# A change to a kernel

A Trainium2 kernel in raw Bass. Each change is traced through the code before it is run; then its result is given, and at the end why.

## The inputs

From the reference program:

~~~python
D_MODEL = 2048
BATCH = 1
SEQ = 256
DEPTH = 1
GRID_W = 64
CTX_LEN = 256
D_MIX = D_MODEL
D_ATTN = D_MIX // 2
D_RWKV = D_MIX - D_ATTN
HEAD_DIM = 64
N_HEADS_A = D_ATTN // HEAD_DIM
N_KV_HEADS = 4
GQA_GROUP = N_HEADS_A // N_KV_HEADS
WINDOW = 128
BLOCK = 128
BAND = BLOCK + 2 * WINDOW
ROPE_BASE = 10000.0
RWKV_HEAD = 64
N_HEADS_R = D_RWKV // RWKV_HEAD
D_DECAY_LORA = max(32, int(round(1.8 * D_RWKV ** 0.5 / 32)) * 32)
D_AAA_LORA = max(32, int(round(1.8 * D_RWKV ** 0.5 / 32)) * 32)
D_GATE_LORA = max(32, int(round(0.6 * D_RWKV ** 0.8 / 32)) * 32)
D_FF = -(-(8 * D_MODEL) // (3 * 256)) * 256
NORM_EPS = 1e-6
LNX_EPS = 64e-5
MASK_VALUE = -1e30
ATTN_SPLITS = (D_ATTN, N_KV_HEADS * HEAD_DIM, N_KV_HEADS * HEAD_DIM)
RWKV_SPLITS = (D_RWKV, D_RWKV, D_RWKV, D_DECAY_LORA, D_DECAY_LORA, D_AAA_LORA, D_AAA_LORA, D_GATE_LORA)
D_IN_ATTN = sum(ATTN_SPLITS)
D_IN_RWKV = sum(RWKV_SPLITS)
D_IN = D_IN_ATTN + D_IN_RWKV
F32 = jnp.float32
DEPTH_2 = 2
def setup_inputs(seed=0):
    out = dict(first_inputs(seed))
    for name, value in second_inputs(seed + 1).items():
        if name != "x":
            out[name + "_2"] = value
    return out
def setup_inputs(seed=0):
    import zlib
    import numpy as np
    out = dict(_drawn_inputs(seed))
    spreads = {}
    factors = {'attn_sink': 8.0,
     'k_a': 4.019,
     'lnx_g': 7.203,
     'lnx_b': 8.0,
     'norm_b_2': 8.0,
     'mem_norm_g_2': 8.0,
     'kv_norm_g_2': 8.0,
     'final_norm_g_2': 2.727}
    for name, (base, spread) in spreads.items():
        noise = np.random.default_rng([zlib.crc32(name.encode()), seed]).standard_normal(out[name].shape)
        drawn = base * np.exp(spread * noise) if base else spread * noise
        out[name] = jnp.asarray(drawn.astype(out[name].dtype))
    for name, factor in factors.items():
        out[name] = (out[name] * factor).astype(out[name].dtype)
    return out
~~~

## The kernel

This version passes the check below. Parts that the changes do not touch are left out, as marked.

~~~python
import itertools
from collections import Counter
from contextlib import ExitStack
import numpy as np
import concourse.bass as bass
from concourse import mybir
F32 = mybir.dt.float32
F32R = mybir.dt.float32r
ALU = mybir.AluOpType
ACT = mybir.ActivationFunctionType
AX = mybir.AxisListType
MUL, ADD, SUB, MAX = ALU.mult, ALU.add, ALU.subtract, ALU.max
T = 256
# ... lines 14 to 55 left out
    for kg, before in enumerate(BESIDE_NORM):
# ... lines 57 to 121 left out
def rest(g):
# ... lines 123 to 153 left out
        self.key, self.banks, self.wide, self.n = key, banks, wide, None
# ... lines 155 to 157 left out
class Program:
# ... lines 159 to 161 left out
        self.A, self.io, self.out, self.sems, self.table = mem.__getitem__, io, out, sems, table
# ... lines 163 to 165 left out
        self.ps = self.A("ps")
        self.names()
    def sig(self, name, key, by=1):
        self.count[name] += by
        if self.live:
            assert self.table[name, key] == self.count[name], (name, key)
        else:
            assert (name, key) not in self.table, (name, key)
            self.table[name, key] = self.count[name]
        return self.sems[name]
    def wait_ge(self, name, key):
        if not self.live:
            return
        v = self.table[name, key]
        if v > self.seen.get(name, 0):
            self.seen[name] = v
            self.e.wait_ge(self.sems[name], v)
    def own(self):
# ... lines 184 to 202 left out
    def pair(self, b):
        return self.ps[:, b:b + 2, :].rearrange("p b n -> p (b n)")
    def cst(self, name, n):
        o = COLS[name]
        return self.cs[:, o:o + n]
    def names(self):
        A = self.A
        self.cs = A("const")
        self.ident, self.ones, self.blk = self.cst("ident", 128), self.cst("ones", 128), self.cst("blk", 128)
# ... lines 212 to 230 left out
        self.wdad = wk[:, 6144:7168].rearrange("p (c n) -> p c n", c=2)
# ... lines 232 to 239 left out
        self.parts = [wk[:, 7168 + 256 * i:7424 + 256 * i] for i in range(2)]
        self.sink = self.cst("sink", 16)
        self.yT = self.mix[:, 8:16, :]
        self.rwc = A("rwc")
        self.joint = {n: A(n).rearrange("p (x c n) -> p x c n", x=2, c=8) for n in
                      ("T1", "R", "U", "Z")}
        for n in ("lw", "t", "u", "Pinv"):
            self.joint[n] = A(n).rearrange("p (c x n) -> p x c n", c=8, x=2)
        self.PP = A("PP").rearrange("p (x c n) -> p x c n", x=2, c=8)
        self.sets = []
        for p in range(2):
            q = {n: A(n + str(p)).rearrange("p (x c n) -> p x c n", x=2, c=8) for n in
                 ("ar", "AKA", "Xt", "X", "BT")}
            for n in ("btok", "ktok", "vtok"):
                q[n] = A(n + str(p)).rearrange("p (c s n) -> p c s n", c=8, s=2)
# ... lines 255 to 260 stand in the diff
        self.wide = [A("ob")[:, i, :] for i in range(2)]
        self.w2 = [wk[:, 512 * i:512 * i + 512].rearrange("p (c n) -> p c n", c=2) for i in range(10)]
        self.gate_sum = wk[:, 5120:5632].rearrange("p (c n) -> p c n", c=2)
# ... lines 264 to 273 left out
        modulation, memory = self.ada_all(), self.memory_kv()
# ... lines 275 to 358 left out
        before = None
# ... lines 360 to 415 left out
        at = T * (R % 2) if R >= 10 else 0
# ... lines 417 to 433 left out
        for b, at in enumerate(job.banks):
# ... lines 435 to 437 left out
        for at, kg in enumerate(kgs):
# ... lines 439 to 460 left out
    def dense(self):
        self.ada_active = True
        last = []
# ... lines 464 to 478 left out
    def nothing(self, *a):
# ... lines 480 to 483 left out
    ev_shift2 = ev_kA = ev_vA = ev_q = rotate_q = ev_r = ev_gd = ev_mem = ev_x = glu_gate = swiglu = nothing
    reload_x = reload_x2 = begin_retention = begin_dilated = end = nothing
# ... lines 486 to 488 left out
    def take(self):
        self.pairs_taken += 1
        return 2 * (self.pairs_taken % 2)
# ... lines 492 to 497 stand in the diff
    def prepare(self, n):
        self.pre_lw(n, self.take())
        yield
        self.pre_ab(n, self.take())
        yield
        self.pre_decay(n, self.take())
        yield
        self.pre_kd(n)
        yield
        self.pre_kh(n)
        yield
        self.pre_v(n, self.take())
        yield
        self.pre_k(n, self.take())
# ... lines 512 to 530 stand in the diff
        k = self.take()
        self.adv_av(n, k)
        yield
        self.adv_r(n, k)
        yield
        self.adv_u(n, self.take())
# ... lines 537 to 616 left out
    bonus_begin = bonus_a = bonus_k = bonus_v = nothing
    def key_norms(self):
        yield from range(10)
    def key_scales(self):
        yield from range(8)
    def out_mean(self, p):
# ... lines 623 to 629 stand in the diff
        self.m2 += 1
        return m, self.then_rotate(self.gemm(name, nt, range(4), self.halved(kind, acts), "v2" if finish[:3] == "rot" else "v",
                                             lambda j: self.finish(finish, j, m)))
    def then_rotate(self, g):
        for i, _ in enumerate(g):
# ... lines 635 to 666 left out
        for tiles, after in groups:
# ... lines 668 to 677 left out
        before = None
        for tiles, after in groups:
# ... lines 680 to 757 left out
def fc(ap):
    return ap.rearrange("p (c n) -> p c n", c=8)
# ... lines 760 to 766 left out
HALF = (slice(0, 64), slice(64, 128))
class Tensor(Program):
# ... lines 769 to 914 left out
    def key_norms(self):
# ... lines 916 to 919 left out
        for c in range(8):
            self.wait_ge("kk_s", ("sq", c))
# ... lines 922 to 926 left out
    def key_scales(self):
        squares = self.A("sq")
        for c in range(8):
            self.bank(c % 2, "kk_v", ("kk", c))
            self.wait_ge("kk_s", ("wide", c))
# ... lines 932 to 935 left out
    def bonus_a(self, c, k):
        aup = self.A("aup")
# ... lines 938 to 943 left out
    def bonus_v(self, c, k):
# ... lines 945 to 953 left out
        self.e.matmul(self.ps[:, k + 1, 0:256], self.blk, self.rk[:, c % 4, :], start=True, stop=True).then_inc(self.sig("out_mm", (c, "rk")), 1)
    def two_banks(self, k, name, key):
        self.bank(k, name, key)
        self.bank(k + 1, name, key)
        return self.ps[:, k:k + 2, :].rearrange("p x (c n) -> p x c n", c=8)
    def pre_lw(self, n, k):
        wup, wd = self.A("wup"), self.A("lora")[:, 0, 64 * n:64 * n + 64]
        self.wait_ge("kk_s", "lora")
        self.wait_ge("ld_rwkv", 3)
        self.two_banks(k, "pre_v", (n, "lw1"))
        for j in range(2):
            for h in HALF:
# ... lines 966 to 985 stand in the diff
                for d, h in enumerate(HALF):
                    m = self.e.matmul(o[h, s, c, :], lhs(r, s, d, c), rhs(r, s, d, c), start=True, stop=True)
        m.then_inc(self.sig(name, key), 1)
    def turned(self, k, src, key):
        for c in range(8):
            at = 128 * (c % 4)
            m = self.e.transpose(self.ps[:, k + c // 4, at:at + 128], src[:, 128 * c:128 * c + 128], self.ident)
        m.then_inc(self.sig("pre_mm", key), 1)
    def pre_v(self, n, k):
        for c in range(4):
            self.wait_ge("ev_v", (("w_v", c, 0), 1))
        self.wait_ge("pre_s", (n, "vb"))
        self.two_banks(k, "pre_s", (n, "vt"))
        self.turned(k, self.A("lw"), (n, "v"))
    def pre_k(self, n, k):
        self.two_banks(k, "pre_s", (n, "kt"))
        self.wait_ge("pre_v", (n, "kh"))
        self.turned(k, self.A("t"), (n, "k"))
    def pre_b(self, n, k):
        self.two_banks(k, "pre_s", (n, "btok"))
        self.wait_ge("pre_v", (n, "bh"))
        self.turned(k, self.A("u"), (n, "b"))
    def pre_bt(self, n, k):
        bh, ar = self.joint["u"], self.sets[n % 2]["ar"]
        o = self.two_banks(k, "pre_v", (n, "BT"))
        self.wait_ge("pre_v", (n, "ar1"))
        self.by_feature(o, lambda r, s, d, c: bh[r, d, c, :], lambda r, s, d, c: ar[r, d, c, :], "pre_mm", (n, "bt"))
    def pre_x(self, n, k):
        bh, ar = self.joint["u"], self.sets[n % 2]["ar"]
        o = self.two_banks(k, "pre_v", (n, "X1"))
        self.by_feature(o, lambda r, s, d, c: ar[r, d, c, :], lambda r, s, d, c: bh[r, d, c, :], "pre_mm", (n, "x"))
    def pre_ak(self, n, k):
# ... lines 1018 to 1037 stand in the diff
                    m = self.e.matmul(o[r, d, a, :], q["BT"][h, s, 2 * a + t, :], q["X"][h, s, 2 * a + t, :], start=True, stop=True)
        m.then_inc(self.sig("inv_mm", (n, lv, s, "T1")), 1)
    def inv_x(self, n, lv, s):
        q, T1, o = self.sets[n % 2], self.joint["T1"], self.x_bank(s).rearrange("p t (a n) -> p t a n", a=4)
        self.wait_ge("inv_v", (n, lv, s, "T1"))
        for a in range(4):
            for t, r in enumerate(HALF):
                for d, h in enumerate(HALF):
# ... lines 1046 to 1056 left out
            at = 128 * (a % 2)
            m = self.e.transpose(o[:, a // 2, at:at + 128], X[:, 128 * a:128 * a + 128], self.ident)
        m.then_inc(self.sig("inv_mm", (n, lv, s, "Xt")), 1)
# ... lines 1060 to 1066 stand in the diff
                for d, h in enumerate(HALF):
                    m = self.e.matmul(o[HALF[c % 2], d, 4 * s + c // 2, :], q["AKA"][h, s, c, :], q["vtok"][h, c, s, :],
                                      start=s == 0 and c < 2, stop=n == 0, skip_group_check=True)
        if n == 0:
            m.then_inc(self.sig("adv_mm", (n, "R")), 1)
    def adv_r(self, n, k):
        q, Z, o = self.sets[n % 2], self.joint["Z"], self.r_out
# ... lines 1074 to 1086 left out
    def adv_u(self, n, k):
        q, R = self.sets[n % 2], self.joint["R"]
# ... lines 1089 to 1097 left out
        m.then_inc(self.sig("adv_mm", (n, "U")), 1)
# ... lines 1099 to 1110 left out
    def solved(self, h, s, c):
        return self.joint["U"][h, c % 2, 4 * s + c // 2, :]
    def adv_z(self, n, k):
        o = self.two_banks(k, "adv_v", (n, "z1" if n else "z"))
        self.wait_ge("pre_s", (n, "kt"))
        self.by_token(o, self.tokens_of(n, "ktok"), self.tokens_of(n, "vtok"), True, False)
        self.wait_ge("pre_s", (n, "btok"))
        self.wait_ge("adv_s", (n, "U"))
        self.by_token(o, self.tokens_of(n, "btok"), self.solved, False, True).then_inc(self.sig("adv_mm", (n, "Z")), 1)
# ... lines 1120 to 1126 stand in the diff
                    m = self.e.matmul(o[r, d, c, :], Z[r, d, c, :], q["arr"][r, d, c, :], start=c == 0, stop=False, skip_group_check=True)
        m.then_inc(self.sig("adv_mm", (n, "YZ")), 1)
# ... lines 1129 to 1135 stand in the diff
    def out_mean(self, p):
        y = self.yT[:, 2 * p:2 * p + 2, :].rearrange("p c n -> p (c n)")
        self.wait_fence(self.f1)
        self.bank(4 + p, "out_s", (p, "rt"))
        self.e.matmul(self.X(p), self.blk, y, start=True, stop=True).then_inc(self.sig("out_mm", (p, "m")), 1)
        yield
        self.wait_ge("out_s", (p, "sq"))
        self.e.matmul(self.X(p), self.blk, self.wide[p % 2], start=True, stop=True).then_inc(self.sig("out_mm", (p, "v")), 1)
# ... lines 1144 to 1237 left out
        at = lambda m: self.ring[m % len(self.ring)]
# ... lines 1239 to 1271 left out
class Scalar(Program):
    own_sem, end_sem = "own_s", "end_s"
    def act(self, out, in_, func, **kw):
        return self.e.activation(out, in_, func, **kw)
# ... lines 1276 to 1298 left out
        return self.act(out, in_, ACT.Sqrt, scale=scale, bias=self.cst("eps", 2)[:, i:i + 1])
# ... lines 1300 to 1339 left out
    def ev_shift2(self, job, dst, c, f):
        self.wait_ge("mm", job.n)
        self.wait_ge("gain_v", "ts")
        for fb in range(2):
            self.act(dst[:, c + fb, :], self.G(job.banks[fb]), ACT.Copy,
                     scale=self.ts_rem[:, f + fb:f + fb + 1]).then_inc(self.sig("own_part", (job.key, fb)), 1)
# ... lines 1346 to 1365 left out
    def ev_r(self, job, n):
        self.wait_ge("mm", job.n)
        self.wait_fence(self.hb_free)
        for fb in range(2):
            f = 2 * n + fb
            self.act(self.rT[:, f, :], self.G(job.banks[0])[:, 256 * fb:256 * fb + 256], ACT.Copy,
                     scale=self.ts_rem[:, f:f + 1]).then_inc(self.sig("own_part", (job.key, fb)), 1)
    def ev_gd(self, job):
        self.wait_ge("mm", job.n)
        self.wait_ge("ada_end", BY_PE[-1])
        for fb in range(2):
            self.act(self.gd[:, fb, :], self.G(job.banks[0])[:, 256 * fb:256 * fb + 256], ACT.Copy,
                     scale=self.ts_rem[:, 26 + fb:27 + fb]).then_inc(self.sig("own_part", (job.key, fb)), 1)
        for fb in range(2):
            self.wait_ge("ev_v", (job.key, fb - 1))
            self.act(self.gd[:, fb, :], self.gd[:, fb, :], ACT.Tanh, scale=0.5).then_inc(self.sig("own_part", (job.key, "t", fb)), 1)
    def attn(self):
        def context(j):
# ... lines 1384 to 1388 left out
            self.act(self.pbuf[j % 2][:, :, 256:512], self.ps[:, 4:6, 256:512], ACT.Copy).then_inc(self.sig("at_s", (j, "c")), 1)
        def soft(j):
            c, p, k = j // 2, self.pbuf[j % 2], 8 * (j % 8)
            self.wait_ge("at_v", (j, "nm"))
            for half in range(2):
                self.act(p[:, half, :], p[:, half, :], ACT.Exp, bias=self.cols[:, k + 2 + half:k + 3 + half],
                         accum_out=self.cols[:, k + 4 + half:k + 5 + half]).then_inc(self.sig("at_s", (j, half, "e")), 1)
            es = self.cols[:, k + 6:k + 8]
            self.wait_ge("at_v", (j, "sink"))
            self.act(es, es, ACT.Exp).then_inc(self.sig("at_s", (j, "es")), 1)
        def transposed(j, half):
            self.wait_ge("at_mm", (j, half, "t"))
            if j >= 2:
                self.wait_ge("at_mm", (j - 2, "o"))
            self.act(self.ptbuf[j % 2][:, half], self.X(2).rearrange("p (b n) -> p b n", b=4), ACT.Copy).then_inc(
                self.sig("at_s", (j, half, "pt")), 1)
        def result(j):
            c, qb = divmod(j, 2)
            if qb:
                self.wait_ge("at_mm", (j, "o"))
                self.act(self.mix[:, c, :], self.X(3)[:, 0:256], ACT.Copy).then_inc(self.sig("at_s", (c, "out")), 1)
# ... lines 1410 to 1426 left out
    def rwkv_load(self):
        self.wait_ge("mod_v", LATE - 1)
        self.e.dma_start(self.A("aup"), self.io["a_up"]).then_inc(self.sig("ld_rwkv", 0, 16), 16)
        self.wait_ge("at_mm", (15, "o"))
        self.wait_ge("at_v", (15, "mask"))
        self.wait_ge("rope_v", (9, "add"))
        for i, (dst, name) in enumerate((("rwc", "rwkv_c"), ("wup", "w_up"), ("w0r", "w0"))):
            self.e.dma_start(self.A(dst), self.io[name]).then_inc(self.sig("ld_rwkv", i + 1, 16), 16)
    def rwkv_lora(self):
        self.wait_ge("ev_v", (("w_wa", 0, 0), 1))
        self.wait_ge("mod_v", LATE - 1)
        f, b = (self.wdad[h].rearrange("p l (o n) -> p l o n", o=2) for h in HALF)
# ... lines 1439 to 1446 stand in the diff
        self.wait_fence(self.hb_free)
        for c in range(8):
            if c >= 2:
                self.wait_ge("kk_mm", c - 2)
            self.act(self.A("sq2")[:, c % 2, :], self.kT[:, c, :], ACT.Square, scale=self.cst("k_k", 8)[:, c:c + 1]).then_inc(self.sig("kk_s", ("sq", c)), 1)
# ... lines 1452 to 1456 left out
        self.act(flat, flat, ACT.Sqrt).then_inc(self.sig("kk_s", "rt"), 1)
        yield
    def key_scales(self):
        inverse = self.A("inv")
        self.wait_ge("mm", self.used["HA"])
        for c in range(8):
            self.wait_ge("kk_v", "rc")
            self.act(self.A("sq")[:, c, :].rearrange("p (b h n) -> p b h n", b=4, h=2),
                     inverse[:, :, c, :].unsqueeze(3).to_broadcast([128, 4, 2, 64]), ACT.Copy).then_inc(self.sig("kk_s", ("wide", c)), 1)
            yield
    def bonus_begin(self):
        self.wait_ge("pre_mm", (7, "lw"))
# ... lines 1469 to 1471 left out
        self.wait_ge("pre_mm", (7, "ab"))
        self.wait_ge("pre_v", (7, "arr1"))
        self.wait_ge("inv_mm", (6, 5, 1, "T1"))
    def bonus_a(self, c, k):
# ... lines 1476 to 1478 left out
        for d in range(2):
            at = 32 + 8 * d + c
            self.act(self.th[:, c % 2, d, :], self.ps[:, k + d, 0:256], ACT.Tanh, bias=self.cols[:, at:at + 1],
                     scale=0.5).then_inc(self.sig("out_s", (c, "th" if d else "th0")), 1)
    def bonus_k(self, c):
        rk = self.rk[:, c % 4, :]
        self.wait_ge("out_v", (c, "rk0"))
        self.act(rk, rk, ACT.Identity, scale=self.cols[:, 16 + c:17 + c], bias=self.cols[:, 24 + c:25 + c]).then_inc(self.sig("out_s", (c, "rk1")), 1)
    def bonus_v(self, c, k):
        self.wait_ge("out_mm", (c, "gate"))
        self.act(self.A(f"gate{c // 4}")[:, c % 4, :], self.ps[:, k, 0:256], ACT.Copy).then_inc(self.sig("out_s", (c, "gate")), 1)
# ... lines 1490 to 1494 left out
    def pre_lw(self, n, k):
        lw = self.A("lw")
        self.wait_ge("pre_v", (n, "lw1"))
        self.act(lw, lw, ACT.Tanh, scale=0.5).then_inc(self.sig("pre_s", (n, "lw0")), 1)
        self.wait_ge("pre_s", (n, "lw0"))
        self.act(lw, lw, ACT.Identity, scale=-0.5 * DECAY, bias=self.A("hk")[:, 16:17]).then_inc(self.sig("pre_s", (n, "lw")), 1)
    def pre_ab(self, n, k):
        t = self.A("t")
# ... lines 1503 to 1516 stand in the diff
    def pre_v(self, n, k):
        self.wait_ge("pre_mm", (n, "v"))
        self.wait_done(n)
        self.act(self.A(f"vtok{n % 2}"), self.pair(k), ACT.Copy).then_inc(self.sig("pre_s", (n, "vt")), 1)
    def pre_k(self, n, k):
        self.wait_ge("pre_mm", (n, "k"))
        self.act(self.A(f"ktok{n % 2}"), self.pair(k), ACT.Copy).then_inc(self.sig("pre_s", (n, "kt")), 1)
    def pre_b(self, n, k):
        self.wait_ge("pre_mm", (n, "b"))
        self.act(self.A(f"btok{n % 2}"), self.pair(k), ACT.Copy).then_inc(self.sig("pre_s", (n, "btok")), 1)
    def inv_xt(self, n, lv, s):
# ... lines 1528 to 1531 left out
        self.act(Xt.rearrange("p (b m) -> p b m", b=2), self.inv_bank(s), ACT.Copy).then_inc(self.sig("inv_s", (n, lv, s)), 1)
    def adv_r(self, n, k):
        self.wait_ge("adv_mm", (n, "R"))
        if n:
            self.wait_ge("adv_mm", (n - 1, "U"))
        self.act(self.A("R"), self.pair(k), ACT.Copy).then_inc(self.sig("adv_s", (n, "R")), 1)
    def adv_u(self, n, k):
        self.wait_ge("adv_mm", (n, "U"))
        if n:
            self.wait_ge("adv_mm", self.last_adv(n - 1))
        self.act(self.A("U"), self.pair(k), ACT.Copy).then_inc(self.sig("adv_s", (n, "U")), 1)
    def adv_y(self, n, k):
        if n < 6:
            self.wait_ge("adv_mm", (n, "Y"))
            for d, tx in enumerate(self.tokens(n, 4)):
                self.act(self.yT[:, :, tx], fc(self.ps[:, k + d, :]), ACT.Copy).then_inc(self.sig("adv_s", (n, "y" if d else "y0")), 1)
# ... lines 1548 to 1564 left out
    def split_mix(self, key, dst, c, n, src):
# ... lines 1566 to 1569 left out
        else:
            for last in self.used_before.values():
                self.wait_ge("mm", last)
# ... lines 1573 to 1584 left out
    def ev_x(self, job, n, gate, r):
# ... lines 1586 to 1591 left out
        if r == 4:
            for c in range(2):
                at = 2 * n + c
                self.act(self.work4[4 + n % 3][:, 2 + c, :], self.xt[:, at, :], ACT.Square,
                         scale=self.cst("final1", 16)[:, at:at + 1]).then_inc(self.sig("sq_s", (5, n) if c else (5, n, 0)), 1)
# ... lines 1597 to 1626 left out
        at = 8 * lay + n
# ... lines 1628 to 1705 left out
class Vector(Program):
    own_sem, end_sem = "own_v", "end_v"
    def tt(self, out, a, b, op):
        return self.e.tensor_tensor(out, a, b, op)
# ... lines 1710 to 1805 left out
        for t, at in ((0, 0), (1, 16)):
# ... lines 1807 to 1852 left out
    def attn(self):
        negative = self.gs[:, 16:32]
        def scores(j):
# ... lines 1856 to 1862 left out
            self.wait_ge("at_v", (j, "mask"))
# ... lines 1864 to 1868 left out
        def soft(j):
# ... lines 1870 to 1876 left out
            for half in range(2):
                self.ts1(p[:, half, :], p[:, half, :], rs[:, half:half + 1], None, MUL).then_inc(self.sig("at_v", (j, half, "p")), 1)
# ... lines 1879 to 1893 left out
    def rwkv_begin(self):
# ... lines 1895 to 1897 left out
        self.e.memset(self.PP[:, :, :, 0], 1.0).then_inc(self.own(), 1)
        self.e.memset(hk[:, 16:17], -0.5 * DECAY).then_inc(self.own(), 1)
        kac = self.cst("k_a", 8)
        self.ts1(cols[:, 16:24], kac, 0.5, None, MUL).then_inc(self.own(), 1)
        for d in range(2):
            self.ts1(hk[:, 0:16].rearrange("p (c x) -> p x c", x=2)[:, d], kac, 0.5, None, MUL).then_inc(self.own(), 1)
        self.ts1(cols[:, 24:32], kac, -1.0, 2.0, MUL, ADD).then_inc(self.own(), 1)
        self.ts1(cols[:, 32:48], self.cst("a0", 16), 0.5, None, MUL).then_inc(self.own(), 1)
    def key_norms(self):
# ... lines 1907 to 1911 left out
        self.wait_ge("kk_s", "rt")
        self.e.reciprocal(inverse, inverse).then_inc(self.sig("kk_v", "rc"), 1)
        yield
    def key_scales(self):
        for c in range(8):
            self.wait_ge("kk_mm", ("in", c))
            self.stt(self.A("kk")[:, c, :], self.kT[:, c, :], self.cst("k_k", 8)[:, c:c + 1], self.G(c % 2), MUL, MUL).then_inc(
                self.sig("kk_v", ("kk", c)), 1)
# ... lines 1920 to 1929 stand in the diff
        return self.rwc[:, at:at + 64].unsqueeze(1).to_broadcast([128, n, 64])
    def wait_done(self, n):
        if n >= 2:
            self.wait_ge("adv_mm", self.last_adv(n - 2))
    def pre_lw(self, n, k):
# ... lines 1935 to 1938 left out
        self.wait_ge("pre_mm", (n, "lw"))
        if n:
            self.wait_ge("pre_mm", (n - 1, "v"))
        self.tt(self.A("lw"), self.pair(k), self.A("w0r"), ADD).then_inc(self.sig("pre_v", (n, "lw1")), 1)
    def pre_ab(self, n, k):
# ... lines 1944 to 1950 stand in the diff
        for d in range(2):
            self.stt(u[:, d], t[:, d], 1.0, kk[:, :, tk[d]], ADD, MUL).then_inc(self.sig("pre_v", (n, f"u{d}")), 1)
    def pre_kd(self, n):
        t, t16, tk = self.joint["t"], fc16(self.A("t")), self.tokens(n)
# ... lines 1955 to 1959 left out
    def pre_kh(self, n):
        t, u, Pinv = self.A("t"), self.A("u"), self.A("Pinv")
        self.wait_ge("pre_v", (n, "kd1"))
        self.wait_ge("pre_s", (n, "Pinv"))
        self.tt(t, t, Pinv, MUL).then_inc(self.sig("pre_v", (n, "kh")), 1)
        self.stt(u, u, -0.5, Pinv, MUL, MUL).then_inc(self.sig("pre_v", (n, "bh")), 1)
    def pre_v(self, n, k):
        ar, kk, tk = self.sets[n % 2]["ar"], self.A("kk"), self.tokens(n)
        self.wait_ge("pre_s", (n, "PP"))
        self.wait_done(n)
        for d in range(2):
            self.tt(ar[:, d], self.PP[:, d, :, 0:64], kk[:, :, tk[d]], MUL).then_inc(self.sig("pre_v", (n, f"ar{d}")), 1)
        if n >= 2:
            self.wait_ge("adv_v", (n - 2, "z"))
        self.e.tensor_copy(self.pcs[n % 2], self.x16(self.PP)[:, :, 64]).then_inc(self.sig("pre_v", (n, "pc")), 1)
    def pre_k(self, n, k):
        if n >= 4:
# ... lines 1977 to 1979 left out
            for d in range(2):
                self.tt(self.sets[n % 2]["arr"][:, d], self.PP[:, d, :, 1:65], self.rT[:, :, tx[d]], MUL).then_inc(self.sig("pre_v", (n, f"arr{d}")), 1)
    def pre_bt(self, n, k):
        self.wait_ge("pre_mm", (n, "bt"))
        self.tt(fc16(self.A(f"BT{n % 2}")), self.bank16(k), self.mask(448, 16), MUL).then_inc(self.sig("pre_v", (n, "BT")), 1)
    def pre_x(self, n, k):
        X = fc16(self.A(f"X{n % 2}"))
        self.wait_ge("pre_mm", (n, "x"))
        if n >= 2:
            self.wait_ge("inv_mm", (n - 2, 5, 1, "Xt"))
        self.tt(X, self.bank16(k), self.mask(0, 16), MUL).then_inc(self.sig("pre_v", (n, "X1")), 1)
        self.wait_ge("pre_v", (n, "X1"))
        self.tt(X, X, self.mask(576, 16), ADD).then_inc(self.sig("pre_v", (n, "X")), 1)
# ... lines 1993 to 2008 stand in the diff
        self.wait_ge("inv_mm", (n, lv, s, "T1"))
        self.tt(T1.rearrange("p (d a n) -> p d a n", d=2, a=4), self.inv_bank(s).rearrange("p d (a n) -> p d a n", a=4),
                mask, MUL).then_inc(self.sig("inv_v", (n, lv, s, "T1")), 1)
# ... lines 2012 to 2015 left out
    def adv_y(self, n, k):
        if n >= 6:
            self.wait_ge("adv_mm", (n, "Y"))
            self.wait_ge("adv_s", (5, "y"))
            for d, tx in enumerate(self.tokens(n, 4)):
                y = self.yT[:, :, tx]
                self.tt(y, y, fc(self.ps[:, k + d, :]), ADD).then_inc(self.sig("adv_v", (n, "y" if d else "y0")), 1)
    def adv_z(self, n, k):
        Z, z16, pc = self.A("Z"), fc16(self.A("Z")), bcol(self.pcs[n % 2], 16, 64)
        self.wait_ge("adv_mm", (n, "Z"))
# ... lines 2026 to 2028 left out
        else:
            self.tt(Z, Z, self.pair(k), ADD).then_inc(self.sig("adv_v", (n, "z1")), 1)
# ... lines 2031 to 2046 left out
    def bonus_v(self, c, k):
        self.wait_ge("out_mm", (c, "rk"))
        self.tt(self.rT[:, c, :], self.ps[:, k + 1, 0:256], self.vT[:, c, 256:512], MUL).then_inc(self.sig("out_v", (c, "bonus")), 1)
# ... lines 2050 to 2060 left out
    def out_rest(self, c):
        y = self.yT[:, c, :]
        self.wait_ge("out_v", (c // 2, "rs"))
        self.stt(y, y, self.cst("lnx_g", 8)[:, c:c + 1], self.A("mu")[:, 256 * c:256 * c + 256], MUL, MUL).then_inc(self.sig("out_v", (c, "y1")), 1)
# ... lines 2065 to 2075 left out
    def ev_x(self, job, n, gate, r):
# ... lines 2077 to 2080 left out
        if job.wide:
            parts = [(fb, self.G(job.banks[fb])[:, T * low:T * low + T], fb if low else ("high", fb)) for low in range(2) for fb in range(2)]
        else:
            parts = [(fb, self.G(job.banks[0])[:, T * fb:T * fb + T], fb - 1) for fb in range(2)]
        for fb, part, key in parts:
# ... lines 2086 to 2093 left out
    def root_of_sums(self, r):
        self.inverse_root(r)
        if r == 4:
            first, second = self.rst
# ... lines 2098 to 2231 left out
    def tt(self, out, a, b, op):
        return self.e.tensor_tensor(out, a, b, op)
# ... lines 2234 to 2292 left out
class Sync(Program):
    def schedule(self):
        A, io = self.A, self.io
        self.e.dma_start(self.cs[:, 0:NCONST], io["consts"]).then_inc(self.sig("ld_const", 0, 16), 16)
# ... lines 2297 to 2325 left out
            self.e.dma_start(self.out[:, c:c + 4, :], self.xt[:, c:c + 4, :]).then_inc(self.sig("st_out", c, 16), 16)
        self.wait_ge("st_out", 12)
        self.wait_ge("st_x", 0)
# ... lines 2329 to 2334 stand in the diff
               ("norm1", 16), ("norm2", 16), ("final1", 16), ("norm_a", 16), ("norm_b", 16), ("mem_g", 16), ("kv_g", 16),
               ("final2", 16), ("ts", 56), ("a0", 16), ("k_k", 8), ("k_a", 8), ("r_k", 8), ("lnx_g", 8), ("lnx_b", 8),
               ("sink", 16), ("sel", 2), ("eps", 2)):
    COLS[_n] = NCONST
    NCONST += _w
def memory(nc, base):
    m = {}
# ... lines 2342 to 2347 stand in the diff
    x, hbh, hbl, hah, hal, mx = 56 * K, 72 * K, 88 * K, 104 * K, 120 * K, 136 * K
    at("x", x, [16, T])
# ... lines 2350 to 2352 left out
    for i, n in enumerate(("hbh", "hbl", "hah", "hal")):
        m[n] = m["halves"][:, i, :, :]
    at("mix", mx, [24, T])
    c = 160 * K
# ... lines 2357 to 2359 left out
    at("gs", c + 5024, [32])
    at("tsr", c + 5152, [28])
# ... lines 2362 to 2368 stand in the diff
    at("tm", c + 2048, [4, T])
    c += 6144
# ... lines 2371 to 2390 stand in the diff
    at("w0r", wk + 20 * K, [1024])
    at("PP", c - 6144, [1040])
    at("hk", c - 6144 + 4160, [17])
    at("sq", hal, [8, 512])
    at("sq2", mx + 8 * K, [2, 512])
    at("inv", c - 6144, [4, 8, 2])
    at("gate0", mx + 20 * K, [4, T])
# ... lines 2398 to 2404 left out
def bass_program(nc, io, out):
    with ExitStack() as ctx:
# ... lines 2407 to 2409 left out
        mem["ps"] = ctx.enter_context(nc.psum_tensor("ps", [128, 8, 512], F32))[:]
# ... lines 2411 to 2419 left out
def tables():
# ... lines 2421 to 2451 left out
    parts = []
    for qb in range(2):
        for dil in (1, 4, 16):
            dist = (128 * qb + p)[:, None] - np.arange(128 * (qb + 1))[None, :]
            ok = (dist >= 0) & (dist % dil == 0) & (dist // dil <= 128)
            parts.append(np.where(ok, 0.0, NEG).astype(f))
# ... lines 2458 to 2464 stand in the diff
    return np.asarray(v).reshape(-1, 128).T
def tiled(w, width=256):
# ... lines 2467 to 2517 left out
~~~

## The check

Each version is built for the chip and then run in the instruction-level simulator with its race detector on. The run must end, and the outputs must be finite and agree with the reference within bounds. A version can fail by a data race, a semaphore race, a deadlock, NaN or inf, wrong values, a read of memory that it has not written, or a refusal by the build. The simulator fills memory that was never written with NaN and refuses most reads of bytes that still belong to an earlier tile. The race detector takes semaphore waits and drains, with what follows from them, as order. Queue order serves between TensorE's matmuls and transposes, except in the row-tile case below; on another engine it does not order a compute instruction's write after an earlier compute instruction's read, whatever the distance. It also counts as data races, when nothing orders them, two engines on one PSUM bank and 32-partition quadrant, reads included; two matmuls from different row tiles of one tiling mode into one bank and quadrant; and two Pool instructions in which different Q7 cores both read or both write the same 16 partitions, the cores being counted from each operand's start partition. A wait on an engine's compute instruction covers its earlier compute instructions. Most reads of SBUF or PSUM bytes last written under another tensor's name are refused, padding included.

## Change 1, to the kernel above

~~~diff
--- before.py
+++ after.py
@@ -255,6 +255,7 @@
             for n, v in (("arr", A("kk")), ("AKAr", self.kT), ("BTr", self.vT)):
                 q[n] = v[:, :, 128 * p:128 * p + 128].rearrange("p c (x n) -> p x c n", x=2)
             self.sets.append(q)
+        self.diag = [self.wdad[:, 0, :], A("lora")[:, 1, :]]
         self.pcs = [self.cols[:, 48 * p:48 * p + 16] for p in range(2)]
         self.th = A("BT0").rearrange("p (i d n) -> p i d n", i=2, d=2)
         self.rk = A("X0").rearrange("p (i n) -> p i n", i=4)
@@ -492,6 +493,8 @@
     pairs_taken = 0
     def chunks(self, n):
         return n, 3 - n if n < 4 else 11 - n
+    def own_blocks(self, i):
+        return self.diag[i]
     def tokens(self, n, first=0):
         f, b = (64 * (ck - first) for ck in self.chunks(n))
         return slice(f, f + 64), slice(b + 63, b - 1 if b else None, -1)
@@ -512,19 +515,24 @@
         yield
         self.pre_b(n, self.take())
         yield
-        self.pre_bt(n, self.take())
-        yield
-        self.pre_x(n, self.take())
-        yield
-        self.pre_ak(n, self.take())
-        yield
-        if n >= 4:
-            self.pre_btr(n, self.take())
-            yield
-            self.pre_akr(n, self.take())
-            yield
+        if n < 4:
+            self.pre_bt(n, self.take())
+            yield
+            self.pre_x(n, self.take())
+            yield
+            self.pre_ak(n, self.take())
+            yield
+        else:
+            for half in range(2):
+                self.pre_bt2(n, half, self.take())
+                yield
+            self.pre_x(n, self.take())
+            yield
+            for half in range(2):
+                self.pre_ak2(n, half, self.take())
+                yield
     def last_pre(self, n):
-        return (n, "akr" if n >= 4 else "ak")
+        return (n, "ak21" if n >= 4 else "ak")
     def last_adv(self, n):
         return (n, "Z" if n < 7 else "Y")
     def advance(self, n):
@@ -623,7 +631,7 @@
         yield from range(3)
     rwkv_lora = rwkv_load = rwkv_begin = out_begin = split_mix = nothing
     out_rest = no_steps
-    pre_lw = pre_ab = pre_decay = pre_v = pre_kd = pre_kh = pre_k = pre_b = pre_bt = pre_x = pre_xt = pre_ak = pre_btr = pre_akr = nothing
+    pre_lw = pre_ab = pre_decay = pre_v = pre_kd = pre_kh = pre_k = pre_b = pre_bt = pre_x = pre_xt = pre_ak = pre_bt2 = pre_ak2 = nothing
     adv_av = adv_r = adv_u = adv_z = adv_yz = adv_y = inv_t1 = inv_x = inv_xt = nothing
     def tile(self, name, nt, kind, acts, finish):
         m = self.m2
@@ -966,20 +974,18 @@
                 m = self.e.matmul(self.ps[h, k + j, :], wd[h, :], wup[h, 512 * j:512 * j + 512], start=True, stop=True)
         m.then_inc(self.sig("pre_mm", (n, "lw")), 1)
     def pre_ab(self, n, k):
-        aup, ad = self.A("aup"), self.A("lora")[:, 1, 64 * n:64 * n + 64]
-        o = self.two_banks(k, "pre_v", (n, "ab1"))
+        aup, ad = self.A("aup"), self.own_blocks(n // 4)[:, 128 * (n % 4):128 * (n % 4) + 128]
+        self.two_banks(k, "pre_v", (n, "ab1"))
+        self.by_blocks(k, aup, ad, (n, "ab"))
+    def by_blocks(self, k, lhs, rhs, key):
         for c in range(8):
-            for d, h in enumerate(HALF):
-                m = self.e.matmul(o[:, d, c, :], aup[h, 128 * c:128 * c + 128], ad[h, :], start=True, stop=True)
-        m.then_inc(self.sig("pre_mm", (n, "ab")), 1)
+            at = 128 * (c % 4)
+            m = self.e.matmul(self.ps[:, k + c // 4, at:at + 128], lhs[:, 128 * c:128 * c + 128], rhs, start=True, stop=True)
+        m.then_inc(self.sig("pre_mm", key), 1)
     def pre_decay(self, n, k):
-        lw, tri = self.A("lw"), self.rwc[:, 640:704]
-        o = self.two_banks(k, "pre_s", (n, "PP"))
+        self.two_banks(k, "pre_s", (n, "PP"))
         self.wait_ge("pre_s", (n, "lw"))
-        for c in range(8):
-            for d, h in enumerate(HALF):
-                m = self.e.matmul(o[:, d, c, :], lw[h, 128 * c:128 * c + 128], tri[h, :], start=True, stop=True)
-        m.then_inc(self.sig("pre_mm", (n, "L")), 1)
+        self.by_blocks(k, self.A("lw"), self.rwc[:, 640:768], (n, "L"))
     def by_feature(self, o, lhs, rhs, name, key):
         for c in range(8):
             for s, r in enumerate(HALF):
@@ -1018,20 +1024,29 @@
         kh, ar = self.joint["t"], self.sets[n % 2]["ar"]
         o = self.two_banks(k, "pre_v", (n, "AKA"))
         self.by_feature(o, lambda r, s, d, c: kh[r, d, c, :], lambda r, s, d, c: ar[r, d, c, :], "pre_mm", (n, "ak"))
-    def pre_btr(self, n, k):
-        bh, arr = self.joint["u"], self.sets[n % 2]["arr"]
-        o = self.two_banks(k, "pre_v", (n, "BTr"))
+    def both_ar(self, n, r, d, c):
+        a, b = sorted((AR_AT[n % 2] + 64 * (8 * d + c), ARR_AT + 512 * c + 128 * (n % 2) + 64 * d))
+        return self.A("all")[r, a:2 * b - a].rearrange("p (x m) -> p x m", x=2)[:, :, 0:64]
+    def two_products(self, n, half, k, lhs, key):
+        o = self.ps[:, k:k + 2, :].rearrange("p s (c m) -> p s c m", c=4)
+        for c in range(4 * half, 4 * half + 4):
+            for s, r in enumerate(HALF):
+                for d, h in enumerate(HALF):
+                    m = self.e.matmul(o[h, s, c % 4, :], lhs[r, d, c, :], self.both_ar(n, r, d, c), start=True, stop=True)
+        m.then_inc(self.sig("pre_mm", key), 1)
+    def pre_bt2(self, n, half, k):
+        self.two_banks(k, "pre_v", (n, f"bt2{half}"))
+        self.wait_ge("pre_v", (n, "ar1"))
         self.wait_ge("pre_v", (n, "arr1"))
-        self.by_feature(o, lambda r, s, d, c: bh[r, d, c, :], lambda r, s, d, c: arr[r, d, c, :], "pre_mm", (n, "btr"))
-    def pre_akr(self, n, k):
-        kh, arr = self.joint["t"], self.sets[n % 2]["arr"]
-        o = self.two_banks(k, "pre_v", (n, "AKAr"))
-        self.by_feature(o, lambda r, s, d, c: kh[r, d, c, :], lambda r, s, d, c: arr[r, d, c, :], "pre_mm", (n, "akr"))
+        self.two_products(n, half, k, self.joint["u"], (n, f"bt2{half}"))
+    def pre_ak2(self, n, half, k):
+        self.two_banks(k, "pre_v", (n, f"ak2{half}"))
+        self.two_products(n, half, k, self.joint["t"], (n, f"ak2{half}"))
     def inv_t1(self, n, lv, s):
         q, o = self.sets[n % 2], self.inv_bank(s).rearrange("p d (a n) -> p d a n", a=4)
         self.wait_ge("inv_s", (n, lv - 1, s))
         if lv == 1:
-            self.wait_ge("pre_v", (n, "BT"))
+            self.wait_ge("pre_v", (n, "BT" if n < 4 else "bt21"))
         for a in range(4):
             for t, r in enumerate(HALF):
                 for d, h in enumerate(HALF):
@@ -1060,7 +1075,7 @@
     def adv_av(self, n, k):
         q = self.sets[n % 2]
         self.r_out = o = self.two_banks(k, "adv_s", (n, "R"))
-        self.wait_ge("pre_v", (n, "AKA"))
+        self.wait_ge("pre_v", (n, "AKA" if n < 4 else "ak21"))
         self.wait_ge("pre_s", (n, "vt"))
         for s in range(2):
             for c in range(8):
@@ -1120,7 +1135,6 @@
     def adv_yz(self, n, k):
         q, Z = self.sets[n % 2], self.joint["Z"]
         self.y_out = o = self.two_banks(k, "adv_s" if n < 6 else "adv_v", (n, "y"))
-        self.wait_ge("pre_v", (n, "arr1"))
         for c in range(8):
             for d in range(2):
                 for r in HALF:
@@ -1129,7 +1143,6 @@
     def adv_y(self, n, k):
         o = self.y_out
         self.wait_ge("adv_mm", (n, "YZ"))
-        self.wait_ge("pre_v", (n, "AKAr"))
         self.by_token(o, self.tokens_of(n, "vtok"), self.pairs_of(n, "AKAr"), False, False)
         self.wait_ge("adv_s", (n, "U"))
         self.by_token(o, self.solved, self.pairs_of(n, "BTr"), False, True).then_inc(self.sig("adv_mm", (n, "Y")), 1)
@@ -1439,8 +1452,13 @@
         to_f, to_b = (self.A("lora")[h].rearrange("p l (o n) -> p l o n", o=2) for h in HALF)
         self.act(to_f[:, 0], f[:, 0], ACT.Tanh).then_inc(self.sig("kk_s", "lora0"), 1)
         self.act(to_b[:, 0], b[:, 0, :, ::-1], ACT.Tanh).then_inc(self.sig("kk_s", "lora1"), 1)
-        self.act(to_f[:, 1], f[:, 1], ACT.Copy).then_inc(self.sig("kk_s", "lora2"), 1)
-        self.act(to_b[:, 1], b[:, 1, :, ::-1], ACT.Copy).then_inc(self.sig("kk_s", "lora"), 1)
+        self.wait_ge("kk_s", "lora1")
+        for i in range(2):
+            a, to = self.wdad[:, 1, 256 * i:256 * i + 256], self.own_blocks(i).rearrange("p (k x n) -> p x k n", k=4, x=2)
+            for x in range(2):
+                v = (a[:, ::-1] if x else a).rearrange("p (k n) -> p k n", k=4)
+                self.act(to[:, x], v, ACT.Copy, scale=self.blk[:, 64 * x:64 * x + 1]).then_inc(
+                    self.sig("kk_s", "lora" if i and x else f"lora{2 + 2 * i + x}"), 1)
     def rwkv_begin(self):
         self.wait_fence(self.f0)
     def key_norms(self):
@@ -1503,14 +1521,14 @@
         self.wait_ge("pre_v", (n, "ab1"))
         self.act(t, t, ACT.Tanh, scale=0.5).then_inc(self.sig("pre_s", (n, "t")), 1)
     def pre_decay(self, n, k):
-        L = self.ps[:, k:k + 2, :].rearrange("p x (c n) -> p x c n", c=8)
+        L = self.ps[:, k:k + 2, :].rearrange("p b (c x n) -> p (b c) x n", c=4, x=2)
         self.wait_ge("pre_mm", (n, "L"))
         if n:
             self.wait_ge("pre_v", (n - 1, "bh"))
-        self.act(self.joint["Pinv"], L, ACT.Exp, scale=-1.0).then_inc(self.sig("pre_s", (n, "Pinv")), 1)
+        self.act(self.A("Pinv"), self.pair(k), ACT.Exp, scale=-1.0).then_inc(self.sig("pre_s", (n, "Pinv")), 1)
         if n:
             self.wait_ge("pre_v", (n - 1, "arr1" if n > 4 else "pc"))
-        self.act(self.PP[:, :, :, 1:65], L, ACT.Exp).then_inc(self.sig("pre_s", (n, "PP")), 1)
+        self.act(self.PP.rearrange("p x c n -> p c x n")[:, :, :, 1:65], L, ACT.Exp).then_inc(self.sig("pre_s", (n, "PP")), 1)
         v = self.joint["lw"]
         self.act(v[:, 0], self.vT[:, :, 64 * n:64 * n + 64], ACT.Copy).then_inc(self.sig("pre_s", (n, "vf")), 1)
         self.act(v[:, 1], self.vT[:, :, self.tokens(n)[1]], ACT.Copy).then_inc(self.sig("pre_s", (n, "vb")), 1)
@@ -1920,10 +1938,8 @@
             yield
     def x16(self, v):
         return v.rearrange("p x c n -> p (x c) n")
-    def bank_pairs(self, k):
-        return self.ps[:, k:k + 2, :].rearrange("p x (c n) -> p x c n", c=8)
     def per_feature(self, v):
-        return v.rearrange("p (x c) -> p x c", x=2).unsqueeze(3).to_broadcast([128, 2, 8, 64])
+        return v.rearrange("p (x c) -> p c x", x=2).unsqueeze(3).to_broadcast([128, 8, 2, 64])
     def bank16(self, k):
         return self.pair(k).rearrange("p (c n) -> p c n", c=16)
     def mask(self, at, n):
@@ -1944,7 +1960,8 @@
         self.wait_ge("pre_mm", (n, "ab"))
         if n:
             self.wait_ge("pre_mm", self.last_pre(n - 1))
-        self.tt(self.joint["t"], self.bank_pairs(k), self.per_feature(self.cst("a0", 16)), ADD).then_inc(self.sig("pre_v", (n, "ab1")), 1)
+        self.tt(self.A("t").rearrange("p (c x n) -> p c x n", c=8, x=2), self.pair(k).rearrange("p (c x n) -> p c x n", c=8, x=2),
+                self.per_feature(self.cst("a0", 16)), ADD).then_inc(self.sig("pre_v", (n, "ab1")), 1)
     def pre_decay(self, n, k):
         t, u, kk, tk = self.joint["t"], self.joint["u"], self.A("kk"), self.tokens(n)
         self.wait_ge("pre_s", (n, "t"))
@@ -1993,16 +2010,19 @@
     def pre_ak(self, n, k):
         self.wait_ge("pre_mm", (n, "ak"))
         self.tt(fc16(self.A(f"AKA{n % 2}")), self.bank16(k), self.mask(448, 16), MUL).then_inc(self.sig("pre_v", (n, "AKA")), 1)
-    def pre_btr(self, n, k):
-        self.wait_ge("pre_mm", (n, "btr"))
-        for s in range(2):
-            self.tt(self.sets[n % 2]["BTr"][:, s], fc(self.ps[:, k + s, :]), self.mask(512, 8), MUL).then_inc(
-                self.sig("pre_v", (n, "BTr" if s else "BTr0")), 1)
-    def pre_akr(self, n, k):
-        self.wait_ge("pre_mm", (n, "akr"))
-        for s in range(2):
-            self.tt(self.sets[n % 2]["AKAr"][:, s], fc(self.ps[:, k + s, :]), self.mask(512, 8), MUL).then_inc(
-                self.sig("pre_v", (n, "AKAr" if s else "AKAr0")), 1)
+    def two_masked(self, n, half, k, own, rest, key):
+        o = self.ps[:, k:k + 2, :].rearrange("p s (c x m) -> p x s c m", c=4, x=2)
+        first = AR_AT[n % 2] > ARR_AT
+        q, cs = self.sets[n % 2], slice(4 * half, 4 * half + 4)
+        self.wait_ge("pre_mm", (n, f"{key}{half}"))
+        for name, at, x in ((own, 448, first), (rest, 512, not first)):
+            mask = self.rwc[:, at:at + 64].unsqueeze(1).unsqueeze(1).to_broadcast([128, 2, 4, 64])
+            last = self.tt(q[name][:, :, cs, :], o[:, int(x)], mask, MUL)
+            last.then_inc(self.sig("pre_v", (n, f"{key}{half}" if name == rest else f"{key}{half}a")), 1)
+    def pre_bt2(self, n, half, k):
+        self.two_masked(n, half, k, "BT", "BTr", "bt2")
+    def pre_ak2(self, n, half, k):
+        self.two_masked(n, half, k, "AKA", "AKAr", "ak2")
     def inv_t1(self, n, lv, s):
         T1 = self.A("T1")[:, 512 * s:512 * s + 512]
         mask = self.rwc[:, 64 * lv:64 * lv + 64].unsqueeze(1).unsqueeze(1).to_broadcast([128, 2, 4, 64])
@@ -2329,6 +2349,8 @@
 SHIFTED = (1, 2, 3)
 RST_READ = {2: ("n_tmp", (0, 15)), 3: ("n_tmp", (1, 15)), 4: ("n_tmp", (2, 15)), 6: ("fin_v", (0, 15)), 7: ("n_tmp", (4, 15))}
 ROT_SCALE = {"rot_q": 1.0, "rot_k": 128 ** -0.5}
+AR_AT = (128 * 256, 32 * 256)
+ARR_AT = 104 * 256
 COLS = {}
 NCONST = 0
 for _n, _w in (("ident", 128), ("ones", 128), ("blk", 128), ("rot32", 128), ("rot128", 128), ("c", 32), ("ada_b", 96),
@@ -2342,6 +2364,7 @@
     def at(name, off, shape, dt=F32):
         m[name] = nc.alloc_sbuf_tensor_at(name, [128, *shape], dt, offset=base + off)[:]
     K = 1024
+    at("all", 0, [53200])
     at("raw", 0, [NRAW, 1024])
     at("whl", 24 * K, [2, NW, 1024], F32R)
     m["wh"], m["wl"] = m["whl"][:, 0], m["whl"][:, 1]
@@ -2362,7 +2385,7 @@
     at("cols", c + 5280, [64])
     c += 5664
     at("phc", c, [1536])
-    at("rwc", c, [704])
+    at("rwc", c, [768])
     at("sc16", c + 4096, [512])
     c += 6144
     at("rst", c, [2, T])
@@ -2371,20 +2394,24 @@
     at("work", c, [7680])
     at("vT", c, [8, 512])
     wk = c
-    at("kk", hah, [8, 512])
+    m["kk"] = m["all"][:, ARR_AT:ARR_AT + 4096].rearrange("p (c n) -> p c n", c=8)
     at("ch", hah + 8 * K, [2048])
     at("hal32", hal, [4096])
     at("hbl32", hbl, [4096])
     at("hb_r", hbh, [8, T])
     at("hb_q", hbh + 8192, [8, T])
-    for i, n in enumerate(("Xt1", "btok1", "lw", "Pinv", "X1", "BT1", "ktok1", "AKA1", "ar1", "vtok1", "T1", "R", "U", "Z")):
-        at(n, 4 * i * K, [1024])
-    for i, n in enumerate(("t", "u", "ar0", "X0")):
-        at(n, hal + 4 * i * K, [1024])
+    for i, n in enumerate(("Xt1", "btok1", "lw", "Pinv", "X1", "BT1", "ktok1", "AKA1", None, "vtok1", "T1", "R", "U", "Z")):
+        if n:
+            at(n, 4 * i * K, [1024])
+    for i, n in enumerate(("t", "u", None, "X0")):
+        if n:
+            at(n, hal + 4 * i * K, [1024])
     for i, n in enumerate(("vtok0", "btok0")):
         at(n, hbh + 8 * K + 4 * i * K, [1024])
     for i, n in enumerate(("BT0", "Xt0", "ktok0", "AKA0")):
         at(n, hbl + 4 * i * K, [1024])
+    for i, o in enumerate(AR_AT):
+        m[f"ar{i}"] = m["all"][:, o:o + 1024]
     at("aup", mx + 16 * K, [1024])
     at("lora", mx + 20 * K, [2, 512])
     at("wup", wk + 16 * K, [1024])
@@ -2458,7 +2485,8 @@
     c["dil_c"] = np.concatenate(parts, 1)
     i, j = (p % 64)[:, None], np.arange(64)[None, :]
     parts = [(i // (2 * n) == j // (2 * n)) & (i // n % 2 == 1) & (j // n % 2 == 0) for n in (1, 2, 4, 8, 16, 32)]
-    parts += [(i // 2 == j // 2) & (j % 2 == 1) & (i % 2 == 0), j > i, j >= i, i == j, i <= j]
+    parts += [(i // 2 == j // 2) & (j % 2 == 1) & (i % 2 == 0), j > i, j >= i, i == j]
+    parts += [(i <= j) & (p[:, None] < 64), (i <= j) & (p[:, None] >= 64)]
     c["rwkv_c"] = np.concatenate([x.astype(f) for x in parts], 1)
     return c
 def columns(v):
~~~

### Trace

1. Hunks in order.
- `names`: `diag` = `wdad[:, 0, :]` and `lora[:, 1, :]`, each [128, 512]; `own_blocks(i)` returns them.
- `prepare`: for n ≥ 4, `pre_bt2` twice, `pre_x`, `pre_ak2` twice; `last_pre` becomes "ak21"; the default names follow.
- Tensor `pre_ab`, `pre_decay`: eight 128×128×128 matmuls through `by_blocks`, banks k and k+1, layout (c x n).
- Tensor `both_ar`, `two_products`, `pre_bt2`, `pre_ak2`: the moving operand is a [64, 2, 64] view of "all".
- `inv_t1`, `adv_av`: waits renamed "bt21", "ak21". `adv_yz`, `adv_y`: waits on "arr1" and "AKAr" removed.
- Scalar `rwkv_lora`: a wait on "lora1", four scaled copies into `diag`.
- Scalar `pre_decay`: `Pinv`, `PP` views follow (c x n).
- Vector: `per_feature`, `pre_ab` in (c x n); `two_masked` writes BT, BTr, AKA, AKAr.
- `memory`: "all" [53200] at 0; `rwc` 768 wide; `kk`, `ar0`, `ar1` become views of "all".
- `tables`: the triangle becomes two 64-column blocks.

2. Addresses. hah = 104 K bytes is element 104·256 = `ARR_AT`. `ar0` at hal + 8 K = 128 K is `AR_AT[0]`; `ar1` at 4·8 K = 32 K is `AR_AT[1]`. All three keep their bytes. "all" spans 212800 bytes. The work area starts at 160 K + 5664 + 6144 + 6144 = 181792 and ends at 181792 + 30720 = 212512 by the printed lines, so "all" reaches 288 bytes further. Against 229376 − 16384 = 212992 usable bytes this leaves 192 bytes for `base`; `base` and lines 2398 to 2404 are left out. `rwc` grows to 3072 bytes, below `sc16` at c + 4096.

3. `both_ar` bounds. With p = 0: ar = 32768 + 64(8d + c), arr = 26624 + 512c + 64d. At c = 0, d = 0: a = 26624, b = 32768, end 2b − a = 38912. At c = 0, d = 1: a = 26688, b = 33280, end 39872. At c = 7, d = 1: a = 30272, b = 33728. With p = 1: ar = 8192 + 64(8d + c), arr = 26752 + 512c + 64d; at c = 7, d = 0: a = 8640, b = 30336, end 52032, step 21696; at c = 7, d = 1: a = 9152, b = 30400, end 51648. Every end is below 53200, every step below 32768, and the step stays inside the row. The arr offset matches `v[:, :, 128 * p:...]` with x = d.

4. Which half is which? For p = 0 arr comes first, so ar is x = 1; `first = AR_AT[0] > ARR_AT` is true and `own` takes `o[:, 1]`. For p = 1 `first` is false and `own` takes x = 0. The output `o[h, s, c % 4, :]` is 128 columns, and the Vector view "p s (c x m)" with c = 4, x = 2 matches it. Mask 512 is that of the removed code, and mask 448 that of `pre_bt` and `pre_ak`. Row tile `r` goes to bank k + s, so two row tiles never share a bank.

5. Names of the bytes. `kk` is written by Vector `key_scales` and `arr` by `pre_k`, `ar` by Vector `pre_v`, all through views of "all"; `both_ar` reads only the two 64-element runs, under "all". `lora[:, 1]` is written whole under "lora": x = 0 and x = 1 each cover 128 partitions and half the columns. `wdad[:, 0]` is written whole under "work". `ch` overlaps `kk[:, 4:8]` by address as before, and no printed line reads it.

6. Values of `diag`. `scale=self.blk[:, 64 * x:64 * x + 1]` is 1 on half x and 0 elsewhere if `blk` is block-diagonal in 64; its table is left out, its use for per-head means fits that. Block i covers tokens 256i onward; x = 1 reverses within the 256, as `b[:, 1, :, ::-1]` with o = 2 did. For n = 0: block 0, columns 0:128; n = 5: block 1, columns 128:256; n = 7: block 1, columns 384:512. The full contraction gives column (x, n) = `aup[half x]`ᵀ · a[half x], the old product for d = x. `wdad[:, 1]` was read on both halves before, so the zero scale meets written values.

7. Same-engine order in `rwkv_lora`. The copies for i = 0 overwrite `wdad[:, 0]`, which both Tanh instructions read; `self.wait_ge("kk_s", "lora1")` covers both. The copies read `wdad[:, 1]` and the scale from `blk`, and write disjoint columns. The key "lora" falls on the last one (i = 1, x = 1), and Tensor `pre_lw` waits on it before `pre_ab`.

8. Lifetime of `wdad[:, 0]`, work elements 6144:6656, bytes wk + 24 K to wk + 26 K, now read until `pre_ab(3)`. `vT` covers wk to wk + 16 K, `wup` to 20 K, `w0r` to 24 K, `parts` starts at element 7168, `gate_sum` ends at 5632. No printed tensor reaches 6144:6656; lines 212 to 239 and 2398 to 2404 are left out. `lora[:, 1]` is read for n = 4 to 7, and `bonus_begin` still waits on `("pre_mm", (7, "ab"))` before `gate0` is written there.

9. `pre_decay`. `rwc[:, 640:768]` is block-diagonal, so column (x, n) sums `lw` over the tokens of half x. `by_blocks` places c at bank k + c // 4, column 128(c % 4), so `pair(k)` is (c x n), the layout of `joint["Pinv"]` and `joint["t"]`. `PP` rearranged to "p c x n" is [128, 8, 2, 64], as is `L` with (b c) merged: bank step 512 = 4·128. `a0` stays indexed (x c), read in c, x order. `rwc` is loaded under the wait `("ld_rwkv", 3)`.

10. Removed waits. `pre_bt2(n, 0)` waits on `(n, "arr1")` on TensorE, and `adv_av(n)` waits on "ak21", which descends from it; `adv_yz(n)` follows `adv_av(n)` in `advance` (the tail is left out). The "ak21" increment sits on the last Vector write, AKAr for c = 4..7, and a wait on it covers all earlier BT, BTr, AKA and AKAr writes. `inv_t1` takes "bt21", which covers BT of both halves. Keys "ar1" and "arr1" exist for n ≥ 4.

11. Write after read. BTr is now written earlier, into `vT[:, :, 128p:128p + 128]`, tokens 0:256. Is a Scalar read of those columns still open? At n = 4, `pre_decay(3)` read them with "vf" and "vb"; Tensor `pre_v(4)` waits on `(4, "vb")`, and "bt20" comes later on TensorE, so Vector's wait on it covers them. Readers from n − 2: Vector `pre_v(n)` runs `wait_done(n)` first, which covers `adv_z` or `adv_y` of n − 2 and with them the earlier matmuls on BT and BTr. AKAr in `kT` follows Vector's own `pre_kd` reads through "kh", which Tensor `pre_k` waits on. Vector `pre_ab(n + 1)` overwrites `t` after `last_pre(n)` = "ak21", the last TensorE reader of `t` and `u`.

12. Banks and progress. Each `take()` is paired with `two_banks(k, "pre_v", (n, "bt2h"))` or "ak2h", the key of the second and last Vector read of that pair; the body of `bank` is left out. The yields of `prepare` stay at five for this tail with n ≥ 4 and three with n < 4, so the interleaving and the alternation of k are unchanged. Every new wait names an increment of an earlier step of the same n, so no cycle forms.

13. Weighing. No printed line gives a certain fault. The open points are the 192-byte margin of "all" and unseen users of work elements 6144:6656. The riskiest new access is the overwrite of `wdad[:, 0]` behind two Tanh reads on ScalarE, closed by `self.wait_ge("kk_s", "lora1")`. The forecast is a pass.

Verdict before the run: it passes the check (chance of passing: 77 in 100).

### Result

The version passed the check. It also gave the right result on a Trainium2 chip.

## Why change 1 passed

A near version read memory that it had not written, or went out of bounds:

~~~text
RuntimeError: Attempt to read data for sbuf tensor all_49 (id: 6) accessed memory that's potentially conflicting with
  - kk_70 (line 2365, 
~~~

From that version to this one:

~~~diff
--- before.py
+++ after.py
@@ -2395,5 +2395,5 @@
     at("vT", c, [8, 512])
     wk = c
-    at("kk", hah, [8, 512])
+    m["kk"] = m["all"][:, ARR_AT:ARR_AT + 4096].rearrange("p (c n) -> p c n", c=8)
     at("ch", hah + 8 * K, [2048])
     at("hal32", hal, [4096])
@@ -2401,12 +2401,16 @@
     at("hb_r", hbh, [8, T])
     at("hb_q", hbh + 8192, [8, T])
-    for i, n in enumerate(("Xt1", "btok1", "lw", "Pinv", "X1", "BT1", "ktok1", "AKA1", "ar1", "vtok1", "T1", "R", "U", "Z")):
-        at(n, 4 * i * K, [1024])
-    for i, n in enumerate(("t", "u", "ar0", "X0")):
-        at(n, hal + 4 * i * K, [1024])
+    for i, n in enumerate(("Xt1", "btok1", "lw", "Pinv", "X1", "BT1", "ktok1", "AKA1", None, "vtok1", "T1", "R", "U", "Z")):
+        if n:
+            at(n, 4 * i * K, [1024])
+    for i, n in enumerate(("t", "u", None, "X0")):
+        if n:
+            at(n, hal + 4 * i * K, [1024])
     for i, n in enumerate(("vtok0", "btok0")):
         at(n, hbh + 8 * K + 4 * i * K, [1024])
     for i, n in enumerate(("BT0", "Xt0", "ktok0", "AKA0")):
         at(n, hbl + 4 * i * K, [1024])
+    for i, o in enumerate(AR_AT):
+        m[f"ar{i}"] = m["all"][:, o:o + 1024]
     at("aup", mx + 16 * K, [1024])
     at("lora", mx + 20 * K, [2, 512])
~~~

The riskiest place is the tensor name under which `both_ar` reads. It fetches the `ar` run and the `arr` run in one moving operand through `self.A("all")[r, a:2 * b - a]`, so it can only read under the name "all". The check refuses most reads of bytes last written under another tensor's name.

The `arr` run lies in `kk`: Vector `pre_k` writes it through `q["arr"]`, a view of `A("kk")`. In the near version `at("kk", hah, [8, 512])` allocated a separate tensor on those bytes. The message names this pair, a read of `all_49` conflicting with `kk_70`. It names no instruction; likely the reader is a matmul of `two_products` in `pre_bt2` at n = 4, where `ARR_AT` = 104·256 = 26624 is the first run.

The passing version makes `m["kk"]` a slice of `m["all"]` from `ARR_AT`, and `m[f"ar{i}"]` slices at `AR_AT`, so writer and reader share one name at unchanged addresses. The message shows only `kk`. The rule comes from the check and the message. The earlier passing kernel read these bytes as `kk`, `ar0` and `ar1`, the names that wrote them.

The trace in hindsight. Step 5 decided it: `kk`, `arr` and `ar` are written "all through views of "all"", the name `both_ar` reads under. Step 13 ranked the overwrite of `wdad[:, 0]` as riskiest; the near version failed on the naming instead.

Step 12 says too much: "Every new wait names an increment of an earlier step of the same n" does not hold for `self.wait_ge("kk_s", "lora1")`, which names no n, nor for Vector `pre_ab(n)`, where `last_pre(n - 1)` now gives "ak21" of n − 1 for n ≥ 5. Both name increments of earlier steps, so its conclusion that no cycle forms stands.

The result settles both open doubts: "all" fits, and no unseen user of work elements 6144:6656 conflicts. Resting on left-out lines: step 2 (`base`, assumed usable size), step 6 (the `blk` table), step 8 (other users of `work`), step 10 (the tail of `advance`), step 11 (the reads of `kT` in `pre_kd`), step 12 (the body of `bank`).

To carry over. When a change reads two aliased SBUF buffers through one enclosing tensor, check that the last write of those bytes before the read goes through a view of that same tensor; most reads of bytes last written at equal addresses under another name are refused by the check.
